# A change to a kernel

A Trainium2 kernel in raw Bass. Each change is traced through the code before it is run; then its result is given, and at the end why.

## The inputs

From the reference program:

~~~python
D_MODEL = 2048
BATCH = 1
SEQ = 256
DEPTH = 2
HEAD_DIM = 128
DIL_CONFIGS = ((128, 1), (512, 4), (2048, 16))
N_GROUPS_A = len(DIL_CONFIGS)
HEADS_PER_GROUP_A = 8
WIDTH_A = HEADS_PER_GROUP_A * HEAD_DIM
N_HEADS_B = D_MODEL // HEAD_DIM
WIDTH_B = N_HEADS_B * HEAD_DIM
ROT_DIM = HEAD_DIM // 4
ROPE_THETA = 500000.0
D_FF = ((8 * D_MODEL + 3 * 256 - 1) // (3 * 256)) * 256
BLOCK = 128
N_A_LAYERS = DEPTH // 2
N_B_LAYERS = DEPTH - N_A_LAYERS
EPS = 1e-6
NEG_INF = -1e30
kernel_name = 'yoco_dilated_fox_hybrid'
_drawn_inputs = setup_inputs
def setup_inputs(seed: int = 0) -> dict:
    key = jax.random.key(seed)
    ks = jax.random.split(key, 24)
    def nrm(k, shape, scale):
        return jax.random.normal(k, shape, jnp.float32) * scale
    def gain(k, shape):
        return 1.0 + 0.02 * jax.random.normal(k, shape, jnp.float32)
    d = D_MODEL
    return {
        'x': nrm(ks[0], (BATCH, SEQ, d), 1.0),
        'c': nrm(ks[1], (BATCH, d), 1.0),
        'w_ada': nrm(ks[2], (DEPTH, d, 6 * d), 0.5 * d ** -0.5),
        'b_ada': nrm(ks[3], (DEPTH, 6 * d), 0.02),
        'g_norm_attn': gain(ks[4], (DEPTH, d)),
        'g_norm_ffn': gain(ks[5], (DEPTH, d)),
        'w_qkv_a': nrm(ks[6], (N_A_LAYERS, d, 3 * N_GROUPS_A * WIDTH_A), d ** -0.5),
        'g_qk_a': gain(ks[7], (N_A_LAYERS, 2, N_GROUPS_A, HEAD_DIM)),
        'w_o_a': nrm(ks[8], (N_A_LAYERS, WIDTH_A, d), WIDTH_A ** -0.5),
        'w_ada_kv': nrm(ks[9], (d, 2 * d), 0.5 * d ** -0.5),
        'b_ada_kv': nrm(ks[10], (2 * d,), 0.02),
        'g_norm_kv': gain(ks[11], (d,)),
        'w_kv': nrm(ks[12], (d, 2 * WIDTH_B), d ** -0.5),
        'g_k_b': gain(ks[13], (HEAD_DIM,)),
        'w_f': nrm(ks[14], (d, N_HEADS_B), 0.5 * d ** -0.5),
        'b_f': jax.random.uniform(ks[15], (N_HEADS_B,), jnp.float32, 1.0, 5.0),
        'w_q_b': nrm(ks[16], (N_B_LAYERS, d, WIDTH_B), d ** -0.5),
        'g_q_b': gain(ks[17], (N_B_LAYERS, HEAD_DIM)),
        'w_o_b': nrm(ks[18], (N_B_LAYERS, WIDTH_B, d), WIDTH_B ** -0.5),
        'w_ffn_in': nrm(ks[19], (DEPTH, d, 2 * D_FF), d ** -0.5),
        'w_ffn_out': nrm(ks[20], (DEPTH, D_FF, d), D_FF ** -0.5),
    }
def setup_inputs(seed=0):
    import zlib
    import numpy as np
    out = dict(_drawn_inputs(seed))
    spreads = {}
    factors = {'g_norm_attn': 8.0,
     'g_norm_ffn': 6.483,
     'g_qk_a': 8.0,
     'b_ada_kv': 8.0,
     'g_norm_kv': 8.0,
     'g_k_b': 8.0,
     'w_f': 6.469,
     'g_q_b': 8.0}
    for name, (base, spread) in spreads.items():
        noise = np.random.default_rng([zlib.crc32(name.encode()), seed]).standard_normal(out[name].shape)
        drawn = base * np.exp(spread * noise) if base else spread * noise
        out[name] = jnp.asarray(drawn.astype(out[name].dtype))
    for name, factor in factors.items():
        out[name] = (out[name] * factor).astype(out[name].dtype)
    return out
~~~

## The kernel

This version passes the check below. Parts that the changes do not touch are left out, as marked.

~~~python
from contextlib import ExitStack, contextmanager
import concourse.bass as bass
from concourse import mybir
P = 128
SEQ, D = 256, 2048
RT = SEQ // P
KT = D // P
CW = 512
GK = 2
RAW = 8
SPLIT = 4
ADA = 4
# ... lines 13 to 20 left out
FJ = D_FF // CW
FFN_OUT_KT = CW // P
NC = D // CW
CG = KT // GK
ADA_BLOCKS_LAYER = 6 * D // ADA_W
HALF = CG // 2
# ... lines 27 to 35 left out
    def step(self, k=1):
        self.n += k
        return self.value()
# ... lines 39 to 49 left out
def build(nc, x, c, w_ada, b_ada, g_norm_attn, g_norm_ffn, w_qkv_a, g_qk_a, w_o_a, w_ada_kv, b_ada_kv, g_norm_kv,
# ... lines 51 to 55 left out
    with ExitStack() as ctx:
        def sb(name, shape, dt=f32):
            return ctx.enter_context(nc.sbuf_tensor(name, shape, dt))
        def sem(name):
            return ctx.enter_context(nc.semaphore(name))
        raw = sb("raw", [P, RAW, GK, CW])
        w_hi = sb("w_hi", [P, SPLIT, GK, CW], f32r)
        w_lo = sb("w_lo", [P, SPLIT, GK, CW], f32r)
        h_hi = sb("h_hi", [P, KT, SEQ], f32r)
        h_lo = sb("h_lo", [P, KT, SEQ], f32r)
        m_hi = sb("m_hi", [P, FFN_OUT_KT, SEQ], f32r)
        m_lo = sb("m_lo", [P, FFN_OUT_KT, SEQ], f32r)
        ada = sb("ada", [P, ADA, ADA_W])
        acc = sb("acc", [P, ADA_W])
        arena = sb("arena", [P, 72 * 256])
        ident = sb("ident", [P, P])
        tri_ones = sb("tri_ones", [P, 2 * P])
        caus = sb("caus", [P, 2 * P])
        cols = sb("cols", [P, 322])
        mods = sb("mods", [P, 14 * KT])
        c_act = sb("c_act", [P, KT])
        block_sum = sb("block_sum", [P, ADA_W // P])
# ... lines 78 to 83 stand in the diff
        ss8 = sb("ss8", [P, 8])
        ms8 = sb("ms8", [P, 8])
        rms8 = sb("rms8", [P, 8])
        rstd8 = sb("rstd8", [P, 8])
        top = sb("top", [P, S_RING, HEAD_BATCH])
        neg_top = sb("neg_top", [P, S_RING, HEAD_BATCH])
        total = sb("total", [P, S_RING, HEAD_BATCH])
        inv_total = sb("inv_total", [P, S_RING, HEAD_BATCH])
        wf_raw = sb("wf_raw", [P, KT, HEADS_B])
        wf_hi = sb("wf_hi", [P, KT, HEADS_B], f32r)
        wf_lo = sb("wf_lo", [P, KT, HEADS_B], f32r)
        bf_rows = sb("bf_rows", [P, HEADS_B])
        gq_scaled = sb("gq_scaled", [P, 1])
        def area(kb, *shape):
            n = 1
            for s in shape:
                n *= s
            flat = arena[:, kb * 256:kb * 256 + n]
            if len(shape) == 1:
                return flat
            names = "abcd"[:len(shape)]
            return flat.rearrange(f"p ({' '.join(names)}) -> p {' '.join(names)}", **dict(zip(names, shape)))
        xs = area(0, RT, D)
        ys = area(16, RT, D)
        yacc = area(16, RT, D)
        vecs = area(52, 3, P)
        qT = area(0, GROUPS * 4, SEQ)
        kT = area(12, GROUPS * 4, SEQ)
        va = area(24, RT, GROUPS, CW)
        oa = area(36, RT, D // 2)
        tq = area(44, 8, P)
        sq = area(48, 8, P)
        s_a = [area(52 + 3 * k, GROUPS, SEQ) for k in range(S_RING)]
        msk_a = area(64, RT * GROUPS * SEQ)
        tq_first = area(56, 8, P)
        pe_tiles = area(64, 2, ADA_W)
        ropes = area(70, 2, P)
        turn4 = area(52, 4, P)
# ... lines 122 to 128 stand in the diff
        fb = area(16, 2, HEAD_BATCH, 3, P)
        s_b = [area(at, HEAD_BATCH, SEQ) for at in (28, 64, 68)]
        bc = acc[:, :].rearrange("p (a h j n) -> p a h j n", a=2, h=2, j=2)
        kTb = area(32, HEADS_B, SEQ)
        vb = area(48, RT, D)
        tqb = area(64, 8, P)
        sqb = area(68, 8, P)
        gqk = sb("gqk", [P, 2, GROUPS * P])
        n_f = RT * HEADS_B
        lf0, lf1, lf2, lf3, z_neg, neg_logf, fq = (
            gqk[:, 0, k * n_f:(k + 1) * n_f].rearrange("p (r h) -> p r h", r=RT) for k in range(7))
        lf = (lf0, lf1, lf2, lf3)
        A, B, C, E = [ctx.enter_context(nc.psum_tensor(f"pair{n}", [P, RT, CW], f32)) for n in "ABCE"]
        PAIR = (A, B, C, E)
        pA, pB, pC, pE = range(4)
# ... lines 144 to 153 left out
        hi_done = sem("hi_done")
        split_done = sem("split_done")
        mm_done = sem("mm_done")
        ada_done = sem("ada_done")
        ada_pe_full = [sem(f"ada_pe_full{k}") for k in range(2)]
        ada_pe_done = sem("ada_pe_done")
        col_done = sem("col_done")
        emptied = [sem(f"emptied{n}") for n in "ABCE"]
        turned = sem("turned")
# ... lines 163 to 168 stand in the diff
        y_done = sem("y_done")
        y_act_done = sem("y_act_done")
        part_act = sem("part_act")
        part_dve = sem("part_dve")
        gain_done = sem("gain_done")
        squared = sem("squared")
        inv8 = sem("inv8")
        root8 = sem("root8")
        roped = sem("roped")
# ... lines 178 to 181 left out
        diag_done = sem("diag_done")
        ones_done = sem("ones_done")
# ... lines 184 to 198 left out
        plan = {}
# ... lines 200 to 212 left out
        def _(pe):
            pe.sem_inc(mm_done, SPLIT)
            pe.sem_inc(col_done, 1)
            uses = [Tally() for _ in PAIR]
# ... lines 217 to 219 left out
            exp_t, y_t, roped_t, diag_t, bc_t = (Tally() for _ in range(5))
            def use(p):
                if uses[p].n:
                    pe.wait_ge(emptied[p], uses[p].value())
                uses[p].step()
            def granule(n, left_hi, left_lo, kt0, pair, first, last):
                pe.wait_ge(split_done, split_t.step())
                for t in range(GK):
                    for r in range(RT):
                        hi = left_hi[:, kt0 + t, r * P:(r + 1) * P]
                        lo = left_lo[:, kt0 + t, r * P:(r + 1) * P]
                        a, z = first and t == 0, last and t == GK - 1
                        nc.tensor.matmul(pair[:, r, :], hi, w_hi[:, n % SPLIT, t, :], start=a, stop=False)
                        nc.tensor.matmul(pair[:, r, :], hi, w_lo[:, n % SPLIT, t, :], start=False, stop=False)
                        mm = nc.tensor.matmul(pair[:, r, :], lo, w_hi[:, n % SPLIT, t, :], start=False, stop=z)
                mm.then_inc(mm_done, 1)
            def chunk(p, n0, norm=None, granules=CG):
                use(p)
                for k in range(granules):
                    if norm is not None and k % 2 == 0:
                        pe.wait_ge(lhs_lo, norm + k // 2 + 1)
                    granule(n0 + k, h_hi, h_lo, k * GK, PAIR[p], k == 0, k == granules - 1)
            def mod_block(p):
                pe.wait_ge(ada_done, ada_t.step(KT))
                use(p)
                for q in range(ADA_W // P):
                    mm = nc.tensor.matmul(wide(PAIR[p])[:, q * P:(q + 1) * P], acc[:, q * P:(q + 1) * P], ident[:, :],
                                          start=True, stop=True, is_transpose=True)
                mm.then_inc(col_done, 1)
            def mod_tile():
# ... lines 250 to 252 left out
                if kt == PE_TILE - 1:
                    use(pE)
# ... lines 255 to 263 left out
            def mod_first_block():
                pe.wait_ge(ada_done, ada_t.step(KT - KT // PE_TILE))
                n = ADA_W // P
                for q in range(n):
                    at = KT // PE_TILE * n + q
                    mm = nc.tensor.matmul(E[:, 0, at:at + 1], acc[:, q * P:(q + 1) * P], tri_ones[:, P:P + 1],
                                          start=True, stop=True)
                mm.then_inc(col_done, 1)
            def turn(p, tiles):
                use(p)
                for k, tile in enumerate(tiles):
                    mm = nc.tensor.matmul(wide(PAIR[p])[:, k * P:(k + 1) * P], tile, ident[:, :], start=True, stop=True,
                                          is_transpose=True)
                mm.then_inc(turned, 1)
            def turn_quarter(e, p, into):
                if e != 3:
                    pe.wait_ge(y_done, y_t.step())
                    pe.wait_ge(y_act_done, y_t.value())
                turn(into, [ys[:, r, kt * P:(kt + 1) * P] for kt in range(4 * p, 4 * p + 4) for r in range(RT)])
            def turn_norm(e):
# ... lines 284 to 297 stand in the diff
                    if n <= last:
                        use(n % 2)
                        scores(n, *steps[n]).then_inc(qk_done, 1)
                        if between is not None:
                            between(n)
                    if 1 <= n <= last + 1:
                        pe.wait_ge(exp_done, exp_t.step())
                        use(pC)
                        probs(n - 1, *steps[n - 1]).then_inc(p_turned, 1)
                    if n >= 2:
                        if n == last + 2:
                            pe.wait_ge(emptied[pC], uses[pC].value())
                        use(pE)
                        outs(n - 2, *steps[n - 2]).then_inc(pv_done, 1)
            pe.wait_ge(vecs_in, 16 * 11)
            use(pC)
            for k, n in enumerate((P, P, 66)):
                mm = nc.tensor.matmul(C[:, 0, k * P:k * P + n], vecs[0:n, k, :], ident[0:n, 0:n], start=True, stop=True,
# ... lines 316 to 321 left out
            for p, into in enumerate((pA, pB, pE)):
                turn_quarter(0, p, into)
            plan["first"] = [u.n for u in uses]
            q_tiles, k_tiles = ([t[:, r * 4 + h, :] for h in range(4) for r in range(RT)] for t in (tq, tq_first))
            for part in range(2):
                for n in range(3 * HALF):
                    p, k = n // HALF, n % HALF
                    if part == 0 and k == 0:
                        use(p)
                    if k % 2 == 0:
                        pe.wait_ge(lhs_lo, 2 * part + k // 2 + 1)
                    granule(3 * HALF * part + n, h_hi, h_lo, (HALF * part + k) * GK, PAIR[p], part == 0 and k == 0,
                            part == 1 and k == HALF - 1)
                    if part == 0:
# ... lines 336 to 341 left out
                    if part == 1 and n == 2 * HALF:
                        pe.wait_ge(roped, roped_t.step())
                        turn(pE, q_tiles)
                if part == 0:
# ... lines 346 to 348 left out
            mod_block(pB)
            for half in range(2):
                plan["qkv", half] = [u.n for u in uses]
                with repeat(pe, GROUPS - (half == 0), (split_t, 3 * CG), (ada_t, KT), (roped_t, 2), (uses[pA], 1), (uses[pB], 2),
                            (uses[pC], 1), (uses[pE], 2)):
                    chunk(pA, 0, norm=0)
                    chunk(pB, CG)
                    pe.wait_ge(roped, roped_t.step())
                    turn(pE, [tq[:, r * 4 + h, :] for h in range(4) for r in range(RT)])
                    chunk(pC, 2 * CG)
                    pe.wait_ge(roped, roped_t.step())
                    turn(pE, [tq[:, r * 4 + h, :] for h in range(4) for r in range(RT)])
                    mod_block(pB)
                def scores(n, h, qt):
                    for g in range(GROUPS):
                        mm = nc.tensor.matmul(wide(PAIR[n % 2])[:, g * SEQ:g * SEQ + keys(qt)],
# ... lines 365 to 367 left out
                def probs(n, h, qt):
                    for g in range(GROUPS):
                        for kt in range(qt + 1):
                            at = g * SEQ + kt * P
                            mm = nc.tensor.matmul(wide(C)[:, at:at + P], s_a[n % S_RING][:, g, kt * P:(kt + 1) * P],
                                                  ident[:, :], start=True, stop=True, is_transpose=True)
# ... lines 374 to 376 left out
                        for kt in range(qt + 1):
                            mm = nc.tensor.matmul(E[:, 0, 0:P], s_a[n % S_RING][:, g, kt * P:(kt + 1) * P],
                                                  va[:, kt, g, h * P:(h + 1) * P], start=g == 0 and kt == 0,
                                                  stop=g == GROUPS - 1 and kt == qt)
                    return mm
                plan["attn", half] = [u.n for u in uses]
                pe.wait_ge(emptied[pC], uses[pC].value())
                pe.wait_ge(emptied[pE], uses[pE].value())
                attention([(h, qt) for h in range(4) for qt in range(RT)], scores, probs, outs)
            pe.wait_ge(emptied[pE], uses[pE].value())
# ... lines 387 to 393 stand in the diff
                chunk(q % 2, q * (CG // 2), granules=CG // 2)
            mod_block(pC)
            def out_chunk(p, n0):
                use(p)
                for k in range(2):
                    granule(n0 + k, m_hi, m_lo, k * GK, PAIR[p], k == 0, k == 1)
            def ffn(e, passes, mod_first):
                def hidden():
                    pe.wait_ge(emptied[pB], uses[pB].value())
                    turn(pE, [mid[:, r, k * P:(k + 1) * P] for k in range(4) for r in range(RT)])
                chunk(pA, 0, norm=4 * e)
                chunk(pB, CG)
                if mod_first:
                    mod_block(pC)
                for times, with_mod in passes:
                    tallies = [(split_t, 3 * CG), (uses[pA], 2), (uses[pB], 1), (uses[pC], 2)]
                    tallies += [(ada_t, KT), (uses[pE], 3)] if with_mod else [(uses[pE], 2)]
                    with repeat(pe, times, *tallies):
                        chunk(pA, 0)
                        hidden()
                        chunk(pB, CG)
                        pe.wait_ge(emptied[pE], uses[pE].value())
                        for k, p in enumerate((pC, pE, pA, pC)):
                            out_chunk(p, 2 * CG + 2 * k)
# ... lines 418 to 427 stand in the diff
            with repeat(pe, 2, (split_t, 4 * CG), (ada_t, KT), (uses[pA], 2), (uses[pB], 2), (uses[pC], 1),
                        (uses[pE], 2)):
                for c2 in range(2):
                    chunk(pA, 2 * c2 * CG, norm=8)
                    chunk(pB, (2 * c2 + 1) * CG)
                    pe.wait_ge(emptied[pA], uses[pA].value())
                    turn(pE, [tqb[:, r * 4 + h, :] for h in range(4) for r in range(RT)])
                mod_block(pC)
            pe.wait_ge(wf_done, 1)
            plan["z"] = [u.n for u in uses]
            use(pC)
# ... lines 439 to 445 left out
            for q in range(4):
                chunk(q % 2, q * CG, norm=12)
                if q:
                    pe.wait_ge(emptied[1 - q % 2], uses[1 - q % 2].value())
                    turn(pE, [tqb[:, r * 4 + h, :] for h in range(4) for r in range(RT)])
                if q == 0:
                    pe.wait_ge(lf_dve, 2)
                    use(pC)
                    nc.tensor.matmul(C[:, 0, 0:HEADS_B], tri_ones[:, 0:P], neg_logf[:, 0, :], start=True, stop=True)
                    nc.tensor.matmul(C[:, 1, 0:HEADS_B], tri_ones[:, P:2 * P], neg_logf[:, 0, :], start=True, stop=False)
                    nc.tensor.matmul(C[:, 1, 0:HEADS_B], tri_ones[:, 0:P], neg_logf[:, 1, :], start=False,
                                     stop=True).then_inc(z_done, 1)
                if q == 2:
                    mod_block(pC)
            def forget_keys(i, into):
# ... lines 461 to 463 left out
                for h in range(2):
                    at = into[:, h * SEQ:(h + 1) * SEQ]
                    nc.tensor.matmul(at[:, 0:P], bc[:, i % 2, h, 0, :], tri_ones[:, 0:P], start=True, stop=True)
                    nc.tensor.matmul(at[:, P:2 * P], bc[:, i % 2, h, 0, :], tri_ones[:, P:2 * P], start=True,
                                     stop=False)
                    mm = nc.tensor.matmul(at[:, P:2 * P], bc[:, i % 2, h, 1, :], tri_ones[:, 0:P], start=False,
                                          stop=True)
                mm.then_inc(fk_done, 1)
            plan["fk"] = uses[pC].n
            use(pC)
            for i in range(2):
                forget_keys(i, C[:, i, :])
            pe.wait_ge(emptied[pB], uses[pB].value())
            turn(pE, [tqb[:, r * 4 + h, :] for h in range(4) for r in range(RT)])
            pe.wait_ge(emptied[pE], uses[pE].value())
            def scores(n, hg, qt):
                for h in range(HEAD_BATCH):
                    head = hg * HEAD_BATCH + h
                    mm = nc.tensor.matmul(wide(PAIR[n % 2])[:, h * SEQ:h * SEQ + keys(qt)],
# ... lines 483 to 485 left out
            def probs(n, hg, qt):
                for h in range(HEAD_BATCH):
                    for kt in range(qt + 1):
                        at = h * SEQ + kt * P
                        mm = nc.tensor.matmul(wide(C)[:, at:at + P], s_b[n % S_RING][:, h, kt * P:(kt + 1) * P],
                                              ident[:, :], start=True, stop=True, is_transpose=True)
# ... lines 492 to 495 left out
                    for kt in range(qt + 1):
                        mm = nc.tensor.matmul(E[:, 0, h * P:(h + 1) * P], s_b[n % S_RING][:, h, kt * P:(kt + 1) * P],
                                              vb[:, kt, head * P:(head + 1) * P], start=kt == 0, stop=kt == qt)
                return mm
            def between(n):
                if n < 6:
                    forget_keys(n + 2, E[:, 1, :])
            plan["attn_b"] = [u.n for u in uses]
            attention([(hg, qt) for hg in range(4) for qt in range(RT)], scores, probs, outs, between)
# ... lines 505 to 511 stand in the diff
                chunk(q % 2, q * CG)
                if q == 2:
                    mod_block(pC)
            turn_norm(4)
            ffn(4, [(2, True), (FJ - 3, False)], False)
        @block.sync
        def _(sp):
            used = Tally()
            m = Tally()
# ... lines 521 to 557 left out
            sp.dma_start(ident[:, :], causal[:, 2 * P:3 * P]).then_inc(vecs_in, 16)
            sp.dma_start(tri_ones[:, :], causal[:, 3 * P:5 * P]).then_inc(vecs_in, 16)
# ... lines 560 to 564 left out
            def load_first_group(n):
                part, q, k = n // (3 * HALF), n // HALF % 3, n % HALF
                at = q * (GROUPS * HEADS_A * P)
                load(n, rows(w_qkv_a[0], HALF * part + k)[:, :, at:at + CW])
# ... lines 569 to 577 left out
            for n in range(3 * HALF, 3 * HALF + SPLIT):
# ... lines 579 to 584 left out
            for n in range(2 * HALF):
                load_first_group(3 * HALF + SPLIT + n)
# ... lines 587 to 593 left out
            for half in range(2):
                done = 1 - half
                with repeat(sp, GROUPS - done, (used, 3 * CG), (m, KT)) as g:
                    for n in range(3 * CG):
                        at = (g + done) * (HEADS_A * P) + (n // CG * GROUPS * HEADS_A * P + half * CW)
                        load(n, rows(w_qkv_a[0], n % CG)[:, :, ds(at, CW)])
                        if n >= CG:
                            load_ada(ada_src(w_mod[0], n - CG, g + (done + 4 + GROUPS * half)))
            for n in range(2 * CG):
# ... lines 603 to 606 left out
                load(n, rows(w_o_a[0], k)[:, :, n // (CG // 2) * CW:(n // (CG // 2) + 1) * CW])
                if n >= CG:
                    load_ada(ada_src(w_mod[0], n - CG, 10))
            def ffn(layer, passes, tiles, pass_tiles=()):
                wi, wo = w_ffn_in[layer], w_ffn_out[layer]
                for n in range(2 * CG):
                    load(n, rows(wi, n % CG)[:, :, n // CG * D_FF:n // CG * D_FF + CW])
# ... lines 614 to 616 left out
                for times, which, first in passes:
                    with repeat(sp, times, (used, 3 * CG), *([(m, KT + (len(pass_tiles) if done == 0 else 0))] if which is not None else [])) as i:
                        for n in range(3 * CG):
                            if n < 2 * CG:
                                at = i * CW + (n // CG * D_FF + (done + 1) * CW)
                                load(n, rows(wi, n % CG)[:, :, ds(at, CW)])
                            else:
                                q, k = (n - 2 * CG) // 2, n % 2
                                hidden = wo.rearrange("(j k t p) n -> k p t j n", p=P, t=GK, k=2)[k]
                                src = hidden[:, :, ds(i + done, 1), q * CW:(q + 1) * CW]
# ... lines 627 to 632 left out
                for n in range(CG):
                    q, k = n // 2, n % 2
                    at = (FJ - 1) * CW + k * GK * P
                    load(n, wo[at:at + GK * P, q * CW:(q + 1) * CW].rearrange("(t p) n -> p t n", p=P))
            ffn(0, [(1, 1, 0), (3, 1, 1), (6, 2, 0)],
                [(kt, 10) for kt in range(CG, KT)] + [(kt, 11) for kt in range(CG)], [(kt, 11) for kt in range(CG, KT)])
            with repeat(sp, 2, (used, 4 * CG), (m, KT)) as i:
                for n in range(4 * CG):
                    q = n // CG
                    load(n, rows(w_kv, n % CG)[:, :, ds(i * (2 * CW) + (q // 2 * CW + q % 2 * D), CW)])
# ... lines 643 to 646 left out
            for n in range(4 * CG):
                load(n, rows(w_q_b[0], n % CG)[:, :, n // CG * CW:(n // CG + 1) * CW])
                if CG <= n < CG + KT:
                    load_ada(ada_src(w_mod[2], n - CG, 8))
            for n in range(4 * CG):
# ... lines 652 to 655 left out
                load(n, rows(w_o_b[0], n % CG)[:, :, n // CG * CW:(n // CG + 1) * CW])
# ... lines 657 to 659 left out
            for q in range(NC):
                sp.wait_ge(x_done, 12 + q + 1)
                sp.dma_start(by_tile(out[0])[:, :, q * CW:(q + 1) * CW], xs[:, :, q * CW:(q + 1) * CW]
# ... lines 663 to 665 left out
        def _(act):
            w_t = Tally()
            turned_t, p_t, top_t, lo_t, root_t, gain_t, inv8_t, ones_t = (Tally() for _ in range(8))
            def split(k):
                act.wait_ge(raw_full[k % RAW], landed(w_t, RAW))
                act.wait_ge(mm_done, w_t.value(1))
                nc.scalar.activation(w_hi[:, k % SPLIT], raw[:, k % RAW], ACT.Copy).then_inc(hi_done, 1)
                w_t.step()
            def round_lhs(p, into):
                act.wait_ge(turned, turned_t.step())
                nc.scalar.activation(into, wide(PAIR[p]), ACT.Copy).then_inc(lhs_hi, 1)
            def square_sums(e, q):
                if e == 0:
                    act.wait_ge(x_in, 16)
                else:
                    act.wait_ge(x_done, {1: 0, 2: 4, 4: 8}[e] + q + 1)
                at = slice(q * CW, (q + 1) * CW)
                for r in range(RT):
                    ins = nc.scalar.activation(ys[:, r, at], xs[:, r, at], ACT.Square, accum_out=ss_parts[:, r, q:q + 1])
# ... lines 685 to 690 stand in the diff
                act.wait_ge(root, root_t.value())
            def normalize(q):
                at = slice(q * CW, (q + 1) * CW)
                nc.scalar.activation(ys[:, 1, at], xs[:, 1, at], ACT.Copy, scale=rstd[:, 1:2]).then_inc(y_act_done, 1)
            def norm(e, full):
                shift, _, _ = NORMS[e]
                if e != 3:
                    root_rows(e)
                    for q in range(2):
                        normalize(q)
                act.wait_ge(gain_done, gain_t.step())
                for p in range(4):
                    act.wait_ge(turned, turned_t.step())
                    if p % 2 == 0:
                        if p:
                            act.wait_ge(lhs_lo, lo_t.value(1))
                        for k in range(4):
                            kt = 4 * p + k
                            ins = nc.scalar.activation(full[p % 2][:, k, :], wide(PAIR[p])[:, k * SEQ:(k + 1) * SEQ],
# ... lines 710 to 712 left out
                        act.wait_ge(emptied[p], plan["norm", e][p] + 1)
                    else:
                        act.wait_ge(emptied[p], plan["norm", e][p] + 1)
# ... lines 716 to 720 left out
            def keep_gate():
                pairs = plan["gate", ones_t.n // 4][0]
                for k in range(4):
                    p = pairs[k // 2]
                    act.wait_ge(ones_done, ones_t.step())
                    ins = nc.scalar.activation(gate[:, k * CW:(k + 1) * CW], PAIR[p][:, k % 2, :], ACT.Copy)
                    ins.then_inc(gate_done if k % 2 == 0 else emptied[p], 1)
            def attention(n_steps, s_tiles, n_parts, n_tops):
                def turn_back(n):
                    act.wait_ge(p_turned, p_t.step())
                    turned_p = wide(C)[:, 0:n_parts * SEQ].rearrange("p (g k) -> p g k", g=n_parts)
                    nc.scalar.activation(s_tiles[n % S_RING][:, :, 0:keys(n % 2)], turned_p[:, :, 0:keys(n % 2)],
                                         ACT.Copy).then_inc(emptied[pC], 1)
# ... lines 734 to 744 left out
            def square(p, into):
                act.wait_ge(mm_done, w_t.value())
                nc.scalar.activation(into, PAIR[p][:, :, :], ACT.Square).then_inc(squared, 1)
            def root_heads():
                act.wait_ge(inv8, inv8_t.step())
                nc.scalar.activation(rstd8[:, :], rms8[:, :], ACT.Sqrt).then_inc(root8, 1)
            act.wait_ge(emptied[pC], 1)
# ... lines 752 to 768 left out
            modulate_quarter(0, lambda k: wide(A)[:, k * SEQ:(k + 1) * SEQ], full0[0]).then_inc(emptied[pA], 1)
            act.wait_ge(emptied[pA], 1)
            round_quarter(0)
            turned_t.step()
            act.wait_ge(emptied[pB], 1)
            round_quarter(1)
            for p in (2, 3):
# ... lines 776 to 779 left out
                if p == 2:
                    for k in range(SPLIT):
                        split(k)
            lo_t.step(4)
            for k in range(SPLIT, 3 * HALF + 2):
                split(k)
# ... lines 786 to 792 left out
            for k in range(3 * HALF + 2, 3 * HALF + SPLIT):
                split(k)
            for k in range(3 * HALF, 6 * HALF):
                split(SPLIT + k)
                if k == 4 * HALF - 1:
                    square(pA, sq)
                if k == 5 * HALF - 1:
                    square(pB, sq)
# ... lines 801 to 807 left out
            nc.scalar.activation(va[:, :, 0, :], C[:, :, :], ACT.Copy).then_inc(emptied[pC], 1)
            nc.scalar.activation(kT[:, 0:4, :].rearrange("p a b -> p (a b)"), wide(E), ACT.Copy
                                 ).then_inc(emptied[pE], 1)
            for half in range(2):
                done = 1 - half
                with repeat(act, GROUPS - done, (w_t, 3 * CG), (turned_t, 2), (inv8_t, 2)) as g:
                    for k in range(3 * CG):
                        split(SPLIT + k)
                        if k == 7:
                            square(pA, sq)
                        if k == 8:
                            root_heads()
                        if k == 15:
                            square(pB, sq)
# ... lines 822 to 829 left out
                    nc.scalar.activation(va[:, :, ds(g + done, 1), :].rearrange("p r g n -> p r (g n)"), C[:, :, :], ACT.Copy
                                         ).then_inc(emptied[pC], 1)
# ... lines 832 to 840 left out
            for k in range(2 * CG):
                split(SPLIT + k)
                if k % 4 == 1 and k > 4:
                    square_sums(1, k // 4 - 1)
            def ffn():
                def part(n, turned_before):
                    for k in range(n):
                        split(SPLIT + k)
                        if k == CG - 1 and turned_before:
                            round_lhs(pE, m_hi[:, :, :])
                        if k == CG:
                            act.wait_ge(mm_done, w_t.value())
                            nc.scalar.activation(silu, A[:, :, :], ACT.Silu).then_inc(emptied[pA], 1)
                part(2 * CG, False)
                with repeat(act, FJ - 1, (w_t, 3 * CG), (turned_t, 1)):
                    part(3 * CG, True)
# ... lines 857 to 860 left out
            for k in range(CG):
                split(SPLIT + k)
# ... lines 863 to 865 left out
            with repeat(act, 2, (w_t, 4 * CG), (turned_t, 2), (inv8_t, 2)) as i:
                for k in range(4 * CG):
                    split(SPLIT + k)
                    if k % (2 * CG) == 7:
                        square(pA, sqb)
                    if k % (2 * CG) == 8:
                        root_heads()
                    if k % (2 * CG) == 2 * CG - 1:
# ... lines 874 to 876 left out
                        nc.scalar.activation(vb[:, :, ds(i * (2 * CW) + q * CW, CW)], B[:, :, :], ACT.Copy
                                             ).then_inc(emptied[pB], 1)
# ... lines 879 to 893 left out
            for q in range(4):
                for k in range(CG):
                    split(SPLIT + k)
# ... lines 897 to 905 left out
            for k in range(4 * CG):
                split(SPLIT + k)
# ... lines 908 to 911 left out
            for k in range(CG - SPLIT):
                split(SPLIT + k)
        @block.vector
        def _(dve):
# ... lines 916 to 925 left out
            def split(k):
                dve.wait_ge(hi_done, lo_t.value(1))
                nc.vector.tensor_tensor(w_lo[:, k % SPLIT], raw[:, k % RAW], w_hi[:, k % SPLIT].bitcast(f32),
                                        ALU.subtract).then_inc(split_done, 1)
                lo_t.step()
            def modulate(first=None):
                slot, kt = m_t.n % ADA, m_t.n % KT
                done = (m_t.n + 4 * KT // PE_TILE) // KT + 1
                if first is not None:
                    kt, done = first[0], first[1] + 1
                dve.wait_ge(ada_full[slot], landed(m_t, ADA))
                if kt == 0:
                    dve.wait_ge(col_done, done if m_t.i is None else m_t.i * (m_t.per // KT) + done)
                    ins = nc.vector.tensor_scalar(acc[:, :], ada[:, slot], c_act[:, 0:1], None, ALU.mult)
                else:
                    dve.wait_ge(ada_done, m_t.value(ADA))
                    ins = nc.vector.scalar_tensor_tensor(out=acc[:, :], in0=ada[:, slot], scalar=c_act[:, kt:kt + 1],
                                                         in1=acc[:, :], op0=ALU.mult, op1=ALU.add)
                ins.then_inc(ada_done, 1)
                m_t.step()
            def modulate_first(t):
                if t % PE_TILE != PE_TILE - 1:
                    modulate((t % KT, t // KT))
            def keep_block(p, place=None):
# ... lines 950 to 952 left out
                if place is None:
                    parts = wide(PAIR[p]).rearrange("p (a b) -> p a b", b=P)
                else:
                    parts = PAIR[p][:, 0, 0:(KT // PE_TILE + 1) * n].rearrange("p (a b) -> p b a", b=n)
# ... lines 957 to 960 left out
            def norm_stats():
# ... lines 962 to 966 left out
                for q in range(NC):
                    at = slice(q * CW, (q + 1) * CW)
# ... lines 969 to 980 left out
            def norm_split(e, full):
                shift, _, _ = NORMS[e]
                def modulated(p):
                    dve.wait_ge(turned, turned_t.value(p + 1))
                    for k in range(4):
                        kt = 4 * p + k
                        ins = nc.vector.tensor_scalar(full[1][:, k, :], wide(PAIR[p])[:, k * SEQ:(k + 1) * SEQ],
# ... lines 988 to 1001 left out
            def lo_of(p, hi, lo):
                dve.wait_ge(lhs_hi, lhs_hi_t.step())
                nc.vector.tensor_tensor(lo, wide(PAIR[p]), hi.bitcast(f32), ALU.subtract).then_inc(emptied[p], 1)
# ... lines 1005 to 1009 left out
            def head_scale(p, into):
                dve.wait_ge(root8, root8_t.step())
                dve.wait_ge(turned, turned_t.value())
                nc.vector.tensor_tensor(into, wide(PAIR[p]).rearrange("p (h d) -> p h d", d=P),
                                        rstd8[:, :].unsqueeze(2).to_broadcast([P, 8, P]), ALU.mult
                                        ).then_inc(emptied[p], 1)
            def diagonal(v, k):
                if k >= 2:
                    dve.wait_ge(ones_done, ones_t.value(k - 1))
                nc.vector.tensor_tensor(diag[:, k % 2].rearrange("p (a b) -> p a b", b=P),
                                        ident[:, :].unsqueeze(1).to_broadcast([P, 4, P]),
                                        vector(v)[:, 4 * k:4 * k + 4].unsqueeze(2).to_broadcast([P, 4, P]), ALU.mult
                                        ).then_inc(diag_done, 1)
            def gate_ready(n):
                pairs, before = plan["gate", n]
                dve.wait_ge(emptied[pairs[1]], before[pairs[1]] + 1)
            def add_gated(p, at, ahead):
                dve.wait_ge(mm_done, lo_t.value(ahead))
                dve.wait_ge(split_done, lo_t.value(RAW))
                for r in range(RT):
                    ins = nc.vector.tensor_tensor(silu[:, r, :], PAIR[p][:, r, :], gate[:, ds(at, CW)], ALU.mult)
                chained(ins)
                for r in range(RT):
                    nc.vector.tensor_tensor(xs[:, r, ds(at, CW)], xs[:, r, ds(at, CW)], silu[:, r, :], ALU.add
                                            ).then_inc(x_done if r else emptied[p], 1)
            def attention(steps, s_tiles, bias, n_parts, n_tops, key, o_rows, between=None):
                before, per = plan[key], n_parts // n_tops
                for n in range(len(steps) + 2):
                    if n < len(steps):
                        o, seen = n % S_RING, keys(steps[n][1])
                        dve.wait_ge(qk_done, qk_t.step())
                        for j in range(n_tops):
                            scores = wide(PAIR[n % 2])[:, j * per * SEQ:(j + 1) * per * SEQ]
# ... lines 1043 to 1063 left out
            nc.vector.tensor_copy(cols[:, :], C[:, 0, 0:322]).then_inc(emptied[pC], 1)
            dve.wait_ge(emptied[pC], 1)
# ... lines 1066 to 1084 left out
            modulate_quarter(1, lambda k: wide(B)[:, k * SEQ:(k + 1) * SEQ], full0[1]).then_inc(emptied[pB], 1)
# ... lines 1086 to 1088 left out
            for k in range(SPLIT // 2):
                split(k)
            for n, tiles in enumerate(TILES_FIRST):
                if SPLIT // 2 + n < 3 * HALF:
                    split(SPLIT // 2 + n)
# ... lines 1094 to 1102 left out
            for p in (2, 3):
                split(3 * HALF + p - 2)
                lo_quarter(p, full0)
            for k in range(3 * HALF + 2, 3 * HALF + SPLIT):
                split(k)
            for n in range(3 * HALF):
                k = 3 * HALF + n
                split(SPLIT + k)
                if k in (4 * HALF - 1, 5 * HALF - 1):
                    head_stats(sq)
                if k in (4 * HALF, 5 * HALF):
                    first = k == 4 * HALF
                    head_scale(pA if first else pB, tq if first else tq_first)
                for _ in range(TILES_SECOND[n]):
                    modulate()
            turned_t.step(2)
            keep_block(pB)
            for half in range(2):
                with repeat(dve, GROUPS - (half == 0), (lo_t, 3 * CG), (m_t, KT), (blk_t, 1), (own_t, 5), (turned_t, 2),
                            (sq_t, 2), (root8_t, 2)):
                    for k in range(3 * CG):
                        split(SPLIT + k)
                        if k < KT:
                            modulate()
                        if k in (7, 16):
                            head_stats(sq)
                        if k == 9:
                            head_scale(pA, tq)
                            turned_t.step()
                        if k == 18:
                            head_scale(pB, tq)
                            turned_t.step()
                    keep_block(pB)
# ... lines 1136 to 1146 left out
            for p in range(2):
                lo_of(p, h_hi[:, 4 * p:4 * p + 4, :].rearrange("p a b -> p (a b)"),
                      h_lo[:, 4 * p:4 * p + 4, :].rearrange("p a b -> p (a b)"))
            turned_t.step(2)
            diagonal(GATES[0], 2)
            diagonal(GATES[0], 3)
            ones_t.step(4)
            gate_ready(0)
            dve.wait_ge(x_in, 32)
# ... lines 1156 to 1166 stand in the diff
                def turned_lo():
                    lo_of(pE, m_hi[:, :, :].rearrange("p a b -> p (a b)"), m_lo[:, :, :].rearrange("p a b -> p (a b)"))
                    turned_t.step()
                def part(n, with_mod, outputs):
                    for k in range(n):
                        split(SPLIT + k)
                        if with_mod and k < KT:
                            modulate()
                        if k == CG and outputs:
                            turned_lo()
                        if k == 2 * CG - 1:
                            dve.wait_ge(emptied[pA], a_t.value(1))
                            chained(nc.vector.tensor_tensor(mid[:, 0, :], silu[:, 0, :], B[:, 0, :], ALU.mult))
                            nc.vector.tensor_tensor(mid[:, 1, :], silu[:, 1, :], B[:, 1, :], ALU.mult
                                                    ).then_inc(emptied[pB], 1)
                        if k >= 2 * CG and k % 2:
                            q = (k - 2 * CG) // 2
                            p = (pC, pE, pA, pC)[q]
                            at = yacc[:, :, q * CW:(q + 1) * CW]
                            nc.vector.tensor_tensor(at, PAIR[p][:, :, :], at, ALU.add).then_inc(emptied[p], 1)
                    a_t.step(2 if outputs else 1)
                a_t = Tally(plan["norm", e][pA] + 1)
                part(2 * CG, mod_first, False)
                if mod_first:
                    keep_block(pC)
                dve.wait_ge(zeroed, layer + 1)
                for times, with_mod in passes:
                    tallies = [(lo_t, 3 * CG), (own_t, 2 if with_mod else 1), (lhs_hi_t, 1), (turned_t, 1), (a_t, 2)]
                    tallies += [(m_t, KT), (blk_t, 1)] if with_mod else []
                    with repeat(dve, times, *tallies):
# ... lines 1197 to 1210 stand in the diff
                        p = (pC, pE, pA, pC)[q]
                        if q == 0:
                            gate_ready(2 * layer + 1)
                        dve.wait_ge(mm_done, SPLIT + n0 + k + 1)
                        at = slice(q * CW, (q + 1) * CW)
                        if q:
                            dve.wait_ge(x_done, 8 * layer + 4 + q)
                        chained(nc.vector.tensor_tensor(yacc[:, :, at], PAIR[p][:, :, :], yacc[:, :, at], ALU.add))
                        for r in range(RT):
                            ins = nc.vector.tensor_tensor(silu[:, r, :], yacc[:, r, at], gate[:, at], ALU.mult)
                        chained(ins)
                        for r in range(RT):
# ... lines 1223 to 1229 stand in the diff
            norm_split(1, full)
# ... lines 1231 to 1236 stand in the diff
                for k in range(4 * CG):
                    split(SPLIT + k)
                    if k % CG < 4:
                        modulate()
                    if k % (2 * CG) == 7:
                        head_stats(sqb)
                    if k % (2 * CG) == 9:
                        head_scale(pA, tqb)
                        turned_t.step()
                keep_block(pC)
# ... lines 1247 to 1249 left out
            ins.then_inc(emptied[pC], 1)
            dve.wait_ge(emptied[pC], plan["z"][pC] + 1)
# ... lines 1252 to 1257 left out
            for q in range(4):
                for k in range(CG):
                    split(SPLIT + k)
                    if q * CG + k < KT:
                        modulate()
# ... lines 1263 to 1265 left out
                if q == 0:
                    dve.wait_ge(z_done, 2)
                    nc.vector.tensor_scalar(fq[:, :, :], C[:, :, 0:HEADS_B], -1.0, None, ALU.mult
                                            ).then_inc(emptied[pC], 1)
                if q == 2:
                    keep_block(pC)
            def forget_bias(i, keys_at):
# ... lines 1273 to 1282 left out
                ins.then_inc(emptied[pC] if i == 1 else fk_read, 1)
                if i == 1:
                    dve.wait_ge(emptied[pC], plan["fk"] + 1)
# ... lines 1286 to 1309 left out
            for k in range(4 * CG):
                last = k == 4 * CG - 1
                if last:
                    add_gated(k // CG % 2, k // CG * CW, 1)
                split(SPLIT + k)
                if k < KT:
                    modulate()
                if k % CG == CG - 1 and not last:
                    add_gated(k // CG % 2, k // CG * CW, 0)
                if k == 3 * CG:
                    keep_block(pC)
# ... lines 1321 to 1325 left out
        def _(pool):
            own_p = Tally()
            def gain_and_rotate(pair, uses_t, which, g, rows):
# ... lines 1329 to 1334 left out
                def part(k):
# ... lines 1336 to 1341 left out
                chained(nc.gpsimd.tensor_tensor(part(0), half(0), cos, ALU.mult),
                        nc.gpsimd.tensor_tensor(part(1), half(1), sin, ALU.mult),
                        nc.gpsimd.tensor_tensor(part(2), half(1), cos, ALU.mult),
                        nc.gpsimd.tensor_tensor(part(3), half(0), sin, ALU.mult))
                chained(nc.gpsimd.tensor_tensor(half(0), part(0), part(1), ALU.subtract))
                nc.gpsimd.tensor_tensor(half(1), part(2), part(3), ALU.add).then_inc(roped, 1)
            gain_and_rotate(pA, plan["first"][pA] + 1, 0, 0, tq)
            gain_and_rotate(pB, plan["first"][pB] + 1, 1, 0, tq_first)
            for half in range(2):
                before, done = plan["qkv", half], 1 - half
                with repeat(pool, GROUPS - done, (own_p, 12)) as g:
                    gain_and_rotate(pA, g + (before[pA] + 1), 0, g + done, tq)
                    gain_and_rotate(pB, g * 2 + (before[pB] + 1), 1, g + done, tq)
# ... lines 1355 to 1358 left out
            for i in range(HEADS_B // 2):
                if i >= 2:
                    pool.wait_ge(fk_done, i - 1)
                for h in range(2):
                    for j in range(RT):
                        ins = nc.gpsimd.tensor_scalar(bc[:, i % 2, h, j, :], tri_ones[:, P:2 * P],
# ... lines 1365 to 1402 left out
~~~

## The check

Each version is built for the chip and then run in the instruction-level simulator with its race detector on. The run must end, and the outputs must be finite and agree with the reference within bounds. A version can fail by a data race, a semaphore race, a deadlock, NaN or inf, wrong values, a read of memory that it has not written, or a refusal by the build. The simulator fills memory that was never written with NaN and refuses most reads of bytes that still belong to an earlier tile. The race detector takes semaphore waits and drains, with what follows from them, as order. Queue order serves between TensorE's matmuls and transposes, except in the row-tile case below; on another engine it does not order a compute instruction's write after an earlier compute instruction's read, whatever the distance. It also counts as data races, when nothing orders them, two engines on one PSUM bank and 32-partition quadrant, reads included; two matmuls from different row tiles of one tiling mode into one bank and quadrant; and two Pool instructions in which different Q7 cores both read or both write the same 16 partitions, the cores being counted from each operand's start partition. A wait on an engine's compute instruction covers its earlier compute instructions. Most reads of SBUF or PSUM bytes last written under another tensor's name are refused, padding included.

## Change 1, to the kernel above

~~~diff
--- before.py
+++ after.py
@@ -78,6 +78,7 @@
         gain = sb("gain", [P, KT])
         ss_parts = sb("ss_parts", [P, RT, NC])
         ss = sb("ss", [P, RT])
+        warm = sb("warm", [P, 1])
         ms = sb("ms", [P, RT])
         rms = sb("rms", [P, RT])
         rstd = sb("rstd", [P, RT])
@@ -122,7 +123,7 @@
         gate = area(48, D)
         silu = area(56, RT, CW)
         mid = area(60, RT, CW)
-        diag = area(60, 2, CW)
+        diag = area(64, 2, CW)
         full = [area(64, 4, SEQ), area(68, 4, SEQ)]
         full0 = [area(36, 4, SEQ), area(40, 4, SEQ)]
         qo = area(0, HEADS_B, SEQ)
@@ -163,6 +164,7 @@
         lhs_hi = sem("lhs_hi")
         lhs_lo = sem("lhs_lo")
         c_done = sem("c_done")
+        warmed = sem("warmed")
         sumsq = sem("sumsq")
         rms_inv = sem("rms_inv")
         root = sem("root")
@@ -284,14 +286,15 @@
                 plan["norm", e] = [u.n for u in uses]
                 for p in range(4):
                     turn_quarter(e, p, p)
-            def gate_rows(pairs):
-                plan["gate", diag_t.n // 4] = pairs, [u.n for u in uses]
-                for p in pairs:
-                    use(p)
-                    for k in range(2):
-                        pe.wait_ge(diag_done, diag_t.step())
-                        nc.tensor.matmul(PAIR[p][:, k, :], tri_ones[:, P:2 * P], diag[:, k, :], start=True,
-                                         stop=True).then_inc(ones_done, 1)
+            def gate_row(pairs, part):
+                if part == 0:
+                    plan["gate", diag_t.n // 4] = pairs, [u.n for u in uses]
+                p = pairs[part]
+                use(p)
+                for k in range(2):
+                    pe.wait_ge(diag_done, diag_t.step())
+                    nc.tensor.matmul(PAIR[p][:, k, :], tri_ones[:, P:2 * P], diag[:, k, :], start=True,
+                                     stop=True).then_inc(ones_done, 1)
             def attention(steps, scores, probs, outs, between=None):
                 last = len(steps) - 1
                 for n in range(len(steps) + 2):
@@ -387,7 +390,8 @@
             pe.wait_ge(consts_in, 16 * 4)
             for p in range(2):
                 turn(p, [oa[:, r, kt * P:(kt + 1) * P] for kt in range(4 * p, 4 * p + 4) for r in range(RT)])
-            gate_rows((pC, pE))
+            for part in range(2):
+                gate_row((pC, pE), part)
             for p in range(2):
                 pe.wait_ge(emptied[p], uses[p].value())
             for q in range(NC):
@@ -418,10 +422,12 @@
                         if with_mod:
                             mod_block(pE)
                 hidden()
-                gate_rows((pA, pB))
+                gate_row((pA, pB), 0)
                 pe.wait_ge(emptied[pE], uses[pE].value())
                 for k, p in enumerate((pC, pE, pA, pC)):
                     out_chunk(p, 2 * k)
+                    if k == 0:
+                        gate_row((pA, pB), 1)
             turn_norm(1)
             ffn(1, [(FJ - 1, True)], True)
             turn_norm(2)
@@ -505,7 +511,8 @@
             pe.wait_ge(emptied[pE], uses[pE].value())
             for p in range(4):
                 turn(p, [qo[:, kt, r * P:(r + 1) * P] for kt in range(4 * p, 4 * p + 4) for r in range(RT)])
-            gate_rows((pC, pE))
+            for part in range(2):
+                gate_row((pC, pE), part)
             for p in range(2):
                 pe.wait_ge(emptied[p], uses[p].value())
             for q in range(NC):
@@ -685,6 +692,7 @@
                 if q == NC - 1:
                     ins.then_inc(sumsq, 1)
             def root_rows(e):
+                nc.scalar.activation(warm[:, :], ident[:, 0:1], ACT.Sqrt).then_inc(warmed, 1)
                 square_sums(e, NC - 1)
                 act.wait_ge(rms_inv, root_t.step())
                 nc.scalar.activation(rstd[:, :], rms[:, :], ACT.Sqrt).then_inc(root, 1)
@@ -1156,11 +1164,12 @@
             for k in range(2 * CG):
                 last = k == 2 * CG - 1
                 if last:
-                    modulate()
                     add_gated(k // 4 % 2, k // 4 * CW, 1)
                 split(SPLIT + k)
                 if not last:
                     modulate()
+                    if k == 1:
+                        modulate()
                     if k % 4 == 3:
                         add_gated(k // 4 % 2, k // 4 * CW, 0)
             def ffn(e, layer, passes, mod_first):
@@ -1197,14 +1206,15 @@
                         part(3 * CG, with_mod, True)
                         if with_mod:
                             keep_block(pE)
-                turned_lo()
                 for k in range(4):
+                    if k == 2:
+                        turned_lo()
                     diagonal(GATES[2 * layer + 1], k)
                 ones_t.step(4)
                 last = layer == 1
                 n0 = lo_t.n - SPLIT
                 for k in range(CG):
-                    if k < SPLIT or not last and k < CG - 1:
+                    if k < SPLIT:
                         split(SPLIT + k)
                     if k % 2:
                         q = k // 2
@@ -1223,7 +1233,7 @@
                             nc.vector.tensor_tensor(xs[:, r, at], xs[:, r, at], silu[:, r, :], ALU.add
                                                     ).then_inc(x_done if r else emptied[p], 1)
                 if not last:
-                    split(SPLIT + CG - 1)
+                    split(CG)
             norm_gain(1)
             norm_stats()
             keep_block(pC)
@@ -1231,6 +1241,8 @@
             ffn(1, 0, [(FJ - 1, True)], True)
             norm_gain(2)
             norm_stats()
+            for k in range(1, SPLIT):
+                split(k)
             norm_split(2, full)
             with repeat(dve, 2, (lo_t, 4 * CG), (m_t, KT), (blk_t, 1), (own_t, 5), (turned_t, 2), (sq_t, 2),
                         (root8_t, 2)):
~~~

### Trace

1. The diff, in order.
   - `warm` [P,1] is added in SBUF.
   - `diag` moves from arena units 60–64 to 64–68.
   - Semaphore `warmed` is added.
   - `gate_rows` becomes `gate_row(pairs, part)`, and the two attention outputs call it for both parts.
   - In the FFN tail, part 1 (pair B) now comes after the first `out_chunk`.
   - `root_rows` gains a Sqrt into `warm`.
   - In the first output projection, one `modulate()` moves from k=15 to k=1.
   - In the DVE FFN tail, `turned_lo` moves behind diagonals 0 and 1, and three of the next phase's splits move behind `norm_stats`.

2. `warm`: is there space, and is its input written?
   - Large buffers: raw 32768, w_hi and w_lo 32768, h_hi and h_lo 32768, m_hi and m_lo 8192, ada 16384, acc 4096, arena 73728. These total 200704 (ADA_W = 1024, from `bc` over `acc`).
   - ident, tri_ones, caus, cols, mods and gqk add 512+1024+1024+1288+896+3072 = 7816. The three wf buffers add 3072.
   - Small buffers add about 612, or about 824 if each is padded to 32 bytes. The sum is about 212416, plus 32 for `warm`: 212448, against about 208 KiB. It fits.
   - `ident` is loaded under `vecs_in`. PE waits `16 * 11`, DVE copies `cols` from C, and ACT starts with `act.wait_ge(emptied[pC], 1)`. That chain puts the load before ACT's read.
   - Sqrt of 0 or 1 is finite. Nothing reads `warm`, and nothing waits on `warmed`. Successive writes lie a whole norm apart, with ACT waiting on results downstream of its own in between.

3. `diag` at 64–68: who else holds those bytes? `msk_a` (1536 floats, 64–70), `full[0]`, `pe_tiles`, `s_b[1]` and `tqb`.
   - Gate 0: does the DVE write of `diag` race the mask reads? DVE queue order would not order it. The last score step is n=7: its result goes to ACT for exp, then to PE for `probs`, to ACT for `turn_back`, and to PE for `outs`, which increments `pv_done`. The DVE waits on `pv_done` lie in left-out lines. PE's printed `pe.wait_ge(emptied[pE], uses[pE].value())` shows that something consumes E afterwards, and the `oa` producer needs that result. The old place overlapped `s_a[2]` (58–61), so it too belonged after attention. The exact diagonal lines are left out.
   - Layer 1 gate: 8 steps with `S_RING` 3 (three `s_b` tiles) put n=7 in `s_b[1]`, exactly 64–68. The old place, 60–64, was the upper half of `vb` row block 1 (heads 8–15), also read last by `outs(7)`. Both places need the same PE instruction finished, so the old ordering carries over.
   - FFN gates: the earlier content is `full[0]`. ACT's rounding reads end in `lhs_hi`, and the lo parts lead to `lhs_lo`, on which PE waits before the granules. The DVE has since waited on `emptied[pA]` after Silu, which waited on those granules. Its own old reads are therefore covered.
   - Reuse by the next norm: ACT's `keep_gate` waits `ones_done` four times, so PE's reads of both `diag` halves are finished before ACT writes `full[0]`.

4. `gate_row` bookkeeping. At part 0, `diag_t.n // 4` is the gate number and `uses` is captured before any `use`. Between the parts only pC is used, so `before[pB] + 1` in `gate_ready` is unchanged. Order of uses in the FFN: pA, pC, pB, pE, pA, pC. Totals per pair equal the former ones, so `plan["norm", e]` holds. Attention sites run parts 0 and 1 back to back, as before.

5. Can the FFN tail deadlock?
   - PE: `hidden()`, then gate part 0 needs diagonals 0 and 1. DVE issues these first, with no wait, since `if k >= 2` guards it.
   - PE then waits `emptied[pE]`. DVE's `turned_lo` waits `lhs_hi`, which ACT gives after `turned`. ACT's lines 857–860 are left out. The old DVE order needed `lhs_hi` before any diagonal, so rounding had to precede the gate copies there.
   - Diagonal 2 waits `ones_done` value 1 and diagonal 3 value 2. Both come from part 0, ahead of the out chunk.
   - `out_chunk(pC, 0)` needs tail granules 0 and 1. The loop splits `SPLIT + k`, so granules 0–3 are already split. ACT may sit in `keep_gate` for values 3 and 4 without holding those granules.
   - Part 1 then writes B, which `hidden()` already found emptied. The later pA chunk waits for `keep_gate`'s release of A.
   No cycle appears.

6. Do PSUM accesses collide? DVE reads E in `turned_lo` while PE writes A; ACT reads A bank 0 while PE writes A bank 1; PE writes C and B, each behind its `use`. These are separate banks. `m_lo` is overwritten only after PE's `turned`, issued behind the old granules, and the Trainium skill's tensor page states that matmuls complete in program order.

7. Moved splits. KT=16 and CG=8. Formerly the tail split k=0..6 and then `SPLIT + CG - 1`: indices 4..11. Now it splits 4..7, then `split(CG)` = 8, then 1, 2, 3 after `norm_stats`. Slots mod 4 for the last four: 0,1,2,3 both times; raw slots mod 8: 0,1,2,3 both times. `lo_t` advances 8 either way. Layer 1 splits four, as before.
   - Does the delay starve SP? Next-phase load j reuses the raw slot of tail granule j, and all eight tail granules are split. Loads 0–7 proceed; load 9 waits for `split(1)`. `norm_stats` depends on square sums, not on later weights.
   - ACT's hi writes wait on `mm_done`, not on these lo parts. Closed.
   - Did the removed splits order the gated adds? Each q>0 waits `x_done, 8 * layer + 4 + q`, which covers the previous use of `silu`. For q=0, `gate_ready` and `mm_done` lie downstream of the earlier `mid` products.

8. Moved `modulate`. Count: k=0 one, k=1 two, k=2..14 one each, k=15 none: 1+2+13 = 16. Tile k+1 is now used at step k≥1. SP issues tile k+1 after weight load k+9, which needs split k+1. At step k, DVE has split up to k+4. At k=14, tile 15 follows weight 23, needing split 15 against 18 done. Ring slots follow `ada_done` in order, and the second call's `ada_done` wait orders `acc`. `add_gated` at k=15 waits `split_done` itself, covering the `silu` reads of k=11.

9. Forecast: the counts agree and no cycle or unordered pair follows from the printed lines. The riskiest new access is DVE's `diag` write over `msk_a`/`s_b[1]`; it is closed by the attention's `pv_done` chain, part of which is in left-out lines. A race there is the residual risk.

Verdict before the run: it passes the check (chance of passing: 83 in 100).

### Result

The version passed the check.

## Why change 1 passed

A near version failed with a data race:

~~~text
RaceCondition: Single-core race (core 0)
READ(arena) without proper synchronization with prior op WRITE(arena) which is DVE instruction #1067, but this READ is only synchronized with DVE instructions through #1066.
Prior Instruction I-12187 : DVE TensorTensor out=[dt.float32@arena_set+15360:[[18432, 128], [1, 512]]] in=[dt.float32@ident_set:[[128, 128], [0, 4], [1, 128]], dt.float32@mods_set+80:[[224, 128], [1, 4], [0, 128]]] op=AluOpType.mult  update:S[diag_done]++1
[cut]
~~~

From that version to this one:

~~~diff
--- before.py
+++ after.py
@@ -124,5 +124,5 @@
         silu = area(56, RT, CW)
         mid = area(60, RT, CW)
-        diag = area(60, 2, CW)
+        diag = area(64, 2, CW)
         full = [area(64, 4, SEQ), area(68, 4, SEQ)]
         full0 = [area(36, 4, SEQ), area(40, 4, SEQ)]
~~~

The easiest place to break is the start of the FFN tail on DVE. Before the change `turned_lo()` came ahead of all four `diagonal` calls. Its `lo_of(pE, ...)` waits on `lhs_hi`, which ACT gives after waiting `turned`, so PE had already transposed `mid` in `hidden()` before DVE wrote `diag`. Now `if k == 2:` puts `turned_lo()` behind diagonals 0 and 1. Those have no wait of their own (`if k >= 2`), so DVE may write `diag` before PE has finished reading `mid`, or before it has begun.

The line that keeps this right is `diag = area(64, 2, CW)`. `mid = area(60, RT, CW)` fills units 60 to 64 and the new `diag` fills 64 to 68. The earlier FFN tenant there, `full[0]`, was finished long before.

The near version differs only in `diag = area(60, 2, CW)`. Its message names a DVE write of 512 floats at arena+15360, which is 60 × 256: `diag[:, 0]`, lying exactly on `mid[:, 0, :]`. A read is ordered only through DVE #1066, and this write is #1067. The reader is not named; it is likely a PE transpose in `hidden()`, since the matmul that uses `diag` waits on `diag_done`. The deciding rule comes from the check and the message: a write and a read of the same bytes by two engines need order from semaphore waits or drains, with what follows from them.

On a chip. No chip run of this version is shown, and a pass in the simulator leaves that open.

The trace in hindsight. Step 3 decided it: it placed the new `diag` at units 64 to 68 and closed the FFN case with `emptied[pA]` after Silu. There is a gap, though: step 5 notes that diagonals 0 and 1 go first with no wait, yet neither it nor step 3 sets that early write against `mid`, the tenant of the old location that `hidden()` reads. The last step therefore named the attention buffers as the riskiest access, not this one. Step 3 on attention, step 5 on ACT's rounding and step 8 on the later tile loads rested on left-out lines; step 3 also listed `pe_tiles` without closing it. The passing run settles these doubts and the moved splits for the simulator only.

To carry over. When a write into shared scratch moves ahead of a call that contains a wait, check whether that wait also protected the scratch's previous tenant, and whether the buffer's new address removes the overlap.
